# A change to a kernel

A Trainium2 kernel in raw Bass. Each change is traced through the code before it is run; then its result is given, and at the end why.

## The inputs

From the reference program:

~~~python
D_MODEL = 2048
BATCH = 1
SEQ = 256
DEPTH = 1
BLOCK = 128
N_BRANCH = 4
BRANCH_W = D_MODEL // 4
A_HEADS = 4
A_HD = BRANCH_W // (2 * A_HEADS)
B_WIDTH = BRANCH_W
B_BLOCKS = 8
B_CONV = 4
B_C = 8.0
C_HEADS = 4
C_HD = BRANCH_W // C_HEADS
D_HEADS = 8
D_KV = 2
D_GROUP = D_HEADS // D_KV
D_HD = BRANCH_W // D_HEADS
WINDOW = 128
D_FF = -(-8 * D_MODEL // (3 * 256)) * 256
IN_SIZES = (
    2 * A_HEADS * A_HD, 2 * A_HEADS * A_HD, 2 * A_HEADS * A_HD,
    B_WIDTH, B_WIDTH,
    C_HEADS * C_HD, C_HEADS * C_HD, C_HEADS * C_HD, C_HEADS,
    D_HEADS * D_HD, D_KV * D_HD, D_KV * D_HD,
    N_BRANCH * D_MODEL,
)
IN_COLS = sum(IN_SIZES)
RMS_EPS = 1e-6
NEG_INF = -1e30
BLK = 128
EPS = 1e-6
NEG = -1e30
TINY = 1e-30
FORCE = 1e4
A_DILATIONS = (1, 4, 16)
A_WINDOWS = (128, 512, 2048)
A_GROUPS = 3
A_HD_2 = 128
B_HEADS = 16
B_KV = 2
B_REP = B_HEADS // B_KV
B_HD = 64
CMP_LEN = 32
CMP_STRIDE = 16
CMP_HIDDEN = 128
SLC_LEN = 64
N_SEL = 16
WIN = 512
N_BRANCH_2 = 2
def setup_inputs(seed=0):
    out = dict(first_inputs(seed))
    for name, value in second_inputs(seed + 1).items():
        if name != "x":
            out[name + "_2"] = value
    return out
def setup_inputs(seed=0):
    import zlib
    import numpy as np
    out = dict(_drawn_inputs(seed))
    spreads = {}
    factors = {'b_gate': 5.916,
     'diff_lk1': 2.735,
     'diff_lq2': 2.823,
     'diff_subln': 3.683,
     'lru_ba': 8.0,
     'lru_bx': 8.0,
     'swa_sinks': 8.0,
     'norm_ffn': 2.813,
     'norm_mix_2': 6.435,
     'pe_cmp_k_2': 8.0,
     'norm_x_2': 8.0,
     'norm_mem_2': 8.0,
     'norm_ffn_2': 34.68,
     'norm_final_2': 32.313}
    for name, (base, spread) in spreads.items():
        noise = np.random.default_rng([zlib.crc32(name.encode()), seed]).standard_normal(out[name].shape)
        drawn = base * np.exp(spread * noise) if base else spread * noise
        out[name] = jnp.asarray(drawn.astype(out[name].dtype))
    for name, factor in factors.items():
        out[name] = (out[name] * factor).astype(out[name].dtype)
    return out
~~~

## The kernel

This version passes the check below. Parts that the changes do not touch are left out, as marked.

~~~python
from contextlib import ExitStack, contextmanager
from collections import defaultdict
import math
import numpy as np
import concourse.bass as bass
from concourse import mybir
F32 = mybir.dt.float32
BF16 = mybir.dt.bfloat16
F32R = mybir.dt.float32r
I32 = mybir.dt.int32
U32 = mybir.dt.uint32
ALU = mybir.AluOpType
ACT = mybir.ActivationFunctionType
AX = mybir.AxisListType
P = 128
D = 2048
T = 256
KC = D // P
# ... lines 19 to 26 left out
N_KEYS = 128
TOPK = 16
HALF = N_KEYS // 2
# ... lines 30 to 32 left out
for _name, _w in (
    ("norm_mix", KC), ("norm_ffn", KC), ("norm_final", KC), ("norm_mix_2", KC), ("norm_x_2", KC),
    ("norm_mem_2", KC), ("norm_ffn_2", KC), ("norm_final_2", KC), ("b_gate", 64), ("conv_w", 16),
# ... lines 36 to 45 left out
def weight_stream():
# ... lines 47 to 81 left out
    for half in range(2):
        e = half * HALF
        s.append((f"u{half}", HALF // 8, [("expert_u_2", e + k, 8, full) for k in range(8)]))
        rows(f"v{half}", "expert_v_2", e, HALF)
# ... lines 86 to 131 left out
LOOP_COUNTS = {
# ... lines 133 to 137 left out
    "PE v0": {"begun": 8, "got xkl_ready": 4},
# ... lines 139 to 141 left out
    "ACT ffn": {"hi": 8, "got land0": 1, "got land1": 1, "got land2": 1, "got land3": 1, "gate_ready": 2, "got scaled": 2},
# ... lines 143 to 145 left out
    "ACT v0": {"hi": 8, "got land0": 1, "got land1": 1, "got land2": 1, "got land3": 1, "xkh_ready": 4},
# ... lines 147 to 149 left out
    "DVE ffn": {"lo": 8, "got land0": 1, "got land1": 1, "got land2": 1, "got land3": 1, "got gate_ready": 2, "free_v0": 1, "free_v1": 1, "scaled": 2, "dve": 2, "free_v4": 1, "free_v5": 1},
# ... lines 151 to 153 left out
    "DVE v0": {"lo": 8, "got land0": 1, "got land1": 1, "got land2": 1, "got land3": 1, "xkl_ready": 4, "got xkh_ready": 4},
# ... lines 155 to 157 left out
def build(nc, dram, out):
# ... lines 159 to 162 left out
    with ctx:
        S = {}
# ... lines 165 to 177 left out
        sem("top_m", "top_e", "idx_ready", "lr_ready", "er_ready", "oh_ready", "g1_staged", "g1_out0", "g1_out1", "g1_in0", "g1_in1", "gbuf_free", "w1_free", "lam_a", "lam_b", "early_ready", "masks_free", "out_ready", "y_ready", "xkh_ready", "xkl_ready", "kv2_ready")
        sem("raw_hi", "raw_lo", "scaled", "sq_sum", "sq_added", "gains_ready", "spread", "a_ready", "gg_in", "rs_done", "nq_ready")
        def sb(name, shape, dt=F32):
            return ctx.enter_context(nc.sbuf_tensor(name, shape, dt))
        def place(name, rest, period):
            skip = (rest - nc.sbuf_base) % period
# ... lines 184 to 189 left out
        place("raw", 0, 128)
        xh, xl = x2[:, :, 0, :], x2[:, :, 1, :]
        raw = sb("raw", [P, RING, D])
        wh = sb("wh", [P, 4, HW], F32R)
        wl = sb("wl", [P, 4, HW], F32R)
        par = sb("par", [P, N_PARAMS])
        ident = sb("ident", [P, P])
        ones = sb("ones", [P, P])
        nd_causal = sb("nd_causal", [P, 2, T])
        nd_cmp = sb("nd_cmp", [P, 2, C_CMP])
# ... lines 200 to 206 stand in the diff
        small = sb("small", [P, 64])
        nmax = sb("nmax", [P, 8])
        ssum = sb("ssum", [P, 8])
        rinv = sb("rinv", [P, 8])
        arena0 = nc.sbuf_base + (192 - nc.sbuf_base) % 256
        arena_bytes = (nc.sbuf_usable_end - arena0) // 64 * 64 - 64
        def at(name, kb, shape, dt=F32):
            size = int(np.prod(shape[1:])) * (2 if dt == BF16 else 4)
            assert kb * 1024 + size <= arena_bytes, (name, kb, size, arena_bytes)
            return nc.alloc_sbuf_tensor_at(name, shape, dt, offset=arena0 + int(kb * 1024))
# ... lines 217 to 224 left out
        aa = at("aa", 16, [P, 4, T])
# ... lines 226 to 231 left out
        qs = at("qs", 48, [P, 3, T])
# ... lines 233 to 242 left out
        vt = at("vt", 80, [P, T])
# ... lines 244 to 275 left out
        memT = at("memT", 32, [P, KC, T])
        sq_m = [at("sq_m0", 0, [P, 8, T]), at("sq_m1", 58, [P, 8, T])]
        qx = at("qx", 48, [P, 4, T])
        vt2 = at("vt2", 81, [P, T])
        kx = at("kx", 56, [P, 4, T])
        vx = at("vx", 60, [P, 4, 2, P])
        yx = at("yx", 64, [P, 4, T])
        ag = at("ag", 0, [P, HALF, T])
        e1t = rstd
        e2t = at("e2t", 64, [P, T])
        g_t = at("g_t", 65, [P, T])
# ... lines 287 to 293 stand in the diff
        keysT = at("keysT", 82, [P, 2, P])
        qt = at("qt", 40, [P, 2, 2, T])
        svs = at("svs", 48, [P, 8, 4 * P])
        sv2 = at("sv2", 64, [P, 4, P])
        vtop = at("vtop", 66, [P, 4, TOPK])
        itop = at("itop", 66.25, [P, 4, TOPK], U32)
        itf = at("itf", 66.5, [P, 4, TOPK])
        ctop = at("ctop", 66.75, [P, 2, TOPK])
        cidx = at("cidx", 67, [P, 2, TOPK], U32)
        cij = at("cij", 67.25, [P, 2, 2, TOPK], U32)
# ... lines 304 to 328 left out
        ROUTE_ROW = 32
# ... lines 330 to 373 left out
        def _(pe):
# ... lines 375 to 402 left out
            def awake(n, b, row=xh[:, 15, :]):
                reserve(b)
                for _ in range(n):
                    mm(reg(b), row[:, 0:P], row, start=True, stop=True)
            def awake_till_std(count, row, b=7):
                awake(8, b, row)
                pe.wait_ge(S["rs_std"], count)
                awake(38, b, row)
            def tile_T(b, reader="a", x_h=xh, x_l=xl, spare=None, spare_at=1, between=None):
                reserve(b)
                o = reg(b)
                for kc0 in range(0, KC, 8):
                    if between is not None and kc0 == 8:
                        between()
                    j = high()
                    for kc in range(kc0, kc0 + 8):
                        quarter(kc)
                        c = slice(kc % 8 * P, (kc % 8 + 1) * P)
                        begin(mm(o, wh[:, j, c], x_h[:, kc, :], start=kc == 0, stop=False), kc % 8 == 0)
                        mm(o, wh[:, j, c], x_l[:, kc, :], start=False, stop=False)
                    if spare is not None and kc0 == 8 * spare_at:
                        reserve(spare)
                        wide(j, spare)
                    low()
                    for kc in range(kc0, kc0 + 8):
                        c = slice(kc % 8 * P, (kc % 8 + 1) * P)
                        m = mm(o, wl[:, j, c], x_h[:, kc, :], start=False, stop=kc == KC - 1)
                m.then_inc(*k.up(f"full_{reader}{b}"))
                fresh.clear()
            def tile_pair(banks, readers):
                reserve(*banks)
                base = k.at("begun")
                slot = [(k.n["begun"] + u) % 4 for u in range(4)]
                for q in range(4):
                    pe.wait_ge(*k.next("raw_hi"))
                    for t, b in enumerate(banks):
                        u = 2 * t + q // 2
                        if q % 2 == 0:
                            pe.wait_ge(S["hi"], base + u + 1)
                            pe.wait_ge(S["lo"], base + u + 1)
                        for kc in range(4 * q, 4 * q + 4):
                            c = slice(kc % 8 * P, (kc % 8 + 1) * P)
                            begin(mm(reg(b), wh[:, slot[u], c], xh[:, kc, :], start=kc == 0, stop=False), kc == 0 and t == 0)
                            mm(reg(b), wl[:, slot[u], c], xh[:, kc, :], start=False, stop=False)
                for q in range(4):
                    pe.wait_ge(*k.next("raw_lo"))
                    for t, b in enumerate(banks):
                        u = 2 * t + q // 2
                        for kc in range(4 * q, 4 * q + 4):
                            c = slice(kc % 8 * P, (kc % 8 + 1) * P)
                            m = mm(reg(b), wh[:, slot[u], c], xl[:, kc, :], start=False, stop=kc == KC - 1)
                            begin(m, (t, kc) in ((1, 4), (1, 12), (1, 13)))
                        if q == 3:
                            m.then_inc(*k.up(f"full_{readers[t]}{b}"))
            def turn_V(taken, b, vt=vt):
                reserve(taken, b)
                for i in range(2):
                    m = nc.tensor.transpose(ps[:, b, i * P:(i + 1) * P], vt[:, i * P:(i + 1) * P], ident[:])
                m.then_inc(*k.up(f"full_a{b}"))
            def parts_T(parts, spare=None):
                kc = 0
                for b, y0, nk in parts:
                    reserve(b)
                    o = reg(b)
                    for n in range(nk):
# ... lines 468 to 472 left out
                        if spare is not None and kc == 1:
                            reserve(spare)
                            wide(j, spare)
# ... lines 476 to 480 left out
            def fill_mix(n, q, spare=None):
                if q == 0:
                    pe.wait_ge(S["y_ready"], {1: 4, 0: 8, 2: 12, 3: 16}[n])
                parts_T([(b, Y_AT[n], 4) for b in mix_banks(n, q)], spare)
# ... lines 485 to 508 left out
            def residual(name, n):
                rows(True, False)
                rows(False, False)
                if n > 4:
                    with k.loop(name, pe, n // 4 - 1):
                        for _ in range(4):
                            rows(False, False)
                rows(False, False)
                rows(False, True)
# ... lines 518 to 548 left out
            def staged(*banks):
                reserve(*banks)
# ... lines 551 to 597 left out
            for h in range(4):
# ... lines 599 to 604 left out
                turn_V(0, 4)
                tile_T(0)
                fill_gate(4 * h)
                staged(0)
                for m in range(2):
                    qk(2 + m, qs[:, 0], ks[:, 0], 64 * m, 64 * m + 64)
# ... lines 611 to 615 left out
                staged(2, 4)
# ... lines 617 to 628 left out
            for h in range(4):
# ... lines 630 to 634 left out
                turn_V(0, 4)
# ... lines 636 to 647 left out
                staged(0)
                pe.wait_ge(*k.next("cum_ready"))
                qk(2, qs[:, 0], ks[:, 0], more=less_cum)
# ... lines 651 to 655 left out
                staged(2, 4)
# ... lines 657 to 661 left out
            for pair in range(4):
                tile_T(0)
                if pair == 0:
                    turn_V(1, 4)
                fill_gate(4 * pair)
                staged(0)
                for hh in range(2):
                    qk(2 + hh, qs[:, 0], ks[:, 1 + pair // 2], 64 * hh, 64 * hh + 64)
# ... lines 670 to 674 left out
                staged(2, 3, 4)
# ... lines 676 to 694 left out
            residual("out", KC)
            marks["ffn"] = k.n["full_v4"], k.n["full_v5"]
            tile_pair((2, 3), "vv")
            tile_T(6, "v")
            tile_T(7, "v", spare=0, between=lambda: sum_added(1, 1))
# ... lines 700 to 704 left out
            residual("down", FT)
# ... lines 706 to 717 left out
            def dil_values(hh):
                staged(7, 3, 4)
                reserve(6)
                for g in range(3):
                    m = pv_T(ps[:, 6, 0:T], lambda kt: vs[:, 3 * hh + g, kt, :], g, g == 0, g == 2)
                m.then_inc(*k.up("full_v6"))
            for n in range(12):
                h, g = n // 3, n % 3
                if n:
                    tile_T(n % 2)
# ... lines 728 to 743 stand in the diff
            marks["last_scores"] = k.n["full_v4"]
            tile_T(1)
            tile_T(0)
            dil_turn()
            tile_T(1)
            dil_values(1)
            turn_V(0, 5)
            tile_T(0)
            tile_T(1)
            turn_V(0, 5)
# ... lines 754 to 797 left out
            for pair in range(8):
# ... lines 799 to 805 left out
                staged(0)
                reserve(6, 7)
                for hh in range(2):
                    for i in range(2):
                        m = mm(ps[:, 6 + hh, i * 16:i * 16 + C_CMP], qs[64 * hh:64 * hh + 64, 0, i * P:(i + 1) * P],
                               kcd[64 * hh:64 * hh + 64, g, 0:C_CMP], start=True, stop=True)
                    m.then_inc(*k.up(f"full_v{6 + hh}"))
                for hh in range(2):
                    for br in range(2):
                        qk(2 + 2 * hh + br, qs[:, 0], kd[:, br, g], 64 * hh, 64 * hh + 64)
# ... lines 816 to 829 left out
            staged(2, 3, 4, 5, 7)
# ... lines 831 to 834 left out
                marks["up_b", u] = k.n[f"full_v{UP_BANKS[u % 2][1]}"]
            pe.wait_ge(S["y_ready"], 28)
            k.n["got y_ready"] = 28
            fill_up(0)
            fill_up(1)
            tile_T(1)
            tile_T(0)
            fill_up(2)
            tile_T(1)
            tile_T(0)
# ... lines 845 to 853 stand in the diff
            tile_T(1)
            sum_quarter(7, tmp, 9)
            tile_T(0)
            tile_T(1)
            tile_T(0)
            tile_T(1)
            turn_V(0, 7)
            normed_x()
            tile_T(0, "a", yh, yl)
            turn_V(1, 7, vt2)
# ... lines 864 to 867 left out
            def cross_values(pair):
                staged(2 + 2 * pair, 3 + 2 * pair, 7, 2)
# ... lines 870 to 878 left out
            staged(1)
# ... lines 880 to 884 left out
            staged(1)
# ... lines 886 to 888 left out
            turn_V(0, 7)
            pe.wait_ge(*k.next("normed"))
            turn_probs([2, 3], 4)
            turn_V(1, 2, vt2)
            cross_values(1)
            awake(12, 0)
            residual("xo", 4)
# ... lines 896 to 898 left out
            def keys_of(h):
                reserve(2)
                for i in range(2):
                    for side in range(2):
                        c = (2 * i + side) * P
                        m = mm(ps[:, 2, c:c + P], qt[:, h % 2, side, i * P:(i + 1) * P], keysT[:, side, :],
                               start=True, stop=True)
                m.then_inc(*k.up("full_a2"))
                marks["keys", h] = k.n["full_a2"]
            def route(n):
                b = 2 + n % 4
                pe.wait_ge(*k.next("oh_ready"))
                pe.wait_ge(*k.next("lr_ready"))
                reserve(b)
                for s in range(4):
                    m = mm(ps[:, b, s * P:(s + 1) * P], oh_l[:, n % 2, s, :], oh_g[:, n % 2, s, :], start=True, stop=True)
                    if s == 2:
# ... lines 916 to 928 stand in the diff
                if c == ROUTE_ROW - 2:
                    pe.wait_ge(*k.next("idx_ready"))
                    for n, src in enumerate((etab[:, :, 0, :], etab[:, :, 1, :], wts[:])):
                        reserve(3 + n)
# ... lines 933 to 942 stand in the diff
            with k.loop("u1", pe, 7):
                for b in range(8):
                    tile_T(b % 2)
            residual("v1", HALF)
            sum_squares()
        @block.scalar
        def _(act):
            k = Counts("ACT", S, found)
            f = nc.scalar.activation
            def own():
                act.wait_ge(*k.own())
            def take(b):
                act.wait_ge(S[f"full_a{b}"], k.at(f"free_a{b}", 1))
            def flag(key):
                own()
                f(small[:, 60:61], ones[:, 0:1], ACT.Copy).then_inc(*k.up(key))
            def half(free=False, width=HW):
                u = k.n["hi"]
                ring = u // 2 % RING
                if u % 2 == 0:
                    act.wait_ge(*k.next(f"land{ring}", 16))
                if not free and u >= 4:
                    hold(act, S["begun"], k.at("hi", -2))
                c = u % 2 * HW
                f(wh[:, u % 4, 0:width], raw[:, ring, c:c + width], ACT.Copy).then_inc(*k.up("hi"))
            def split(free=False, width=HW):
                half()
                half(free, width)
            def done(b, meanwhile=None):
                half()
                if meanwhile is not None:
                    meanwhile()
                take(b)
                half(True)
# ... lines 977 to 996 left out
            def early_rows(src):
                act.wait_ge(*k.next("early_ready"))
                for j in range(2):
                    xsplit(src, j, k.at("hi", -4))
            def residual(src, name, n, more=True, between=None, early=False):
                act.wait_ge(*k.next("src_ready"))
                if not early:
                    for j in range(2):
                        xsplit(src, j, k.at("hi", -4))
                if between is not None:
                    for j in range(n - 4):
                        split()
                        xsplit(src, 2 + j, k.at("hi", -3))
                        between(j)
                elif n > 4:
                    with k.loop(name, act, n // 4 - 1) as i:
                        for j in range(4):
                            split()
                            xsplit(src, i * 4 + (2 + j), k.at("hi", -3))
                for j in range(2):
                    split()
                    xsplit(src, n - 2 + j, k.at("hi", -3))
                if more:
                    split()
            def norm(src, arrived=None, parts=True, hi="raw_hi"):
                for q in range(4):
# ... lines 1023 to 1025 left out
                    elif q < len(arrived):
# ... lines 1027 to 1037 left out
            def evac(b, dst, scale=None):
                take(b)
                src = ps[:, b, 0:T]
                if scale is None:
                    f(dst, src, ACT.Copy).then_inc(*k.up(f"free_a{b}"))
                else:
                    f(dst, src, ACT.Copy, scale=scale).then_inc(*k.up(f"free_a{b}"))
# ... lines 1045 to 1054 left out
            def probs_out(maps, n_blocks=3, banks=(2, 3, 4, 5)):
                for m in maps:
                    b = banks[m]
                    take(b)
# ... lines 1059 to 1079 left out
            def lru_gate(ct):
                act.wait_ge(*k.next("gg_in"))
                f(gg[:, ct, :], gg[:, ct, :], ACT.Gelu_apprx_tanh).then_inc(*k.up("act"))
                for b, dst, bias in ((2, rr, "ba"), (3, ii, "bx")):
                    take(b)
# ... lines 1085 to 1098 left out
            def lru_decays():
                act.wait_ge(*k.next("lam_b"))
                own()
                for ct in range(4):
                    f(aa[:, ct, :], rr[:, ct, :], ACT.Exp, scale=small[:, ct:ct + 1]).then_inc(*k.up("act"))
# ... lines 1104 to 1115 left out
            for h in range(4):
                done(0)
                evac(0, vt[:])
# ... lines 1119 to 1121 left out
                evac(1, qs[:, 0], 64.0 ** -0.5)
                evac(4, flat(vs[:, h % 2]))
# ... lines 1124 to 1126 left out
                evac(0, ks[:, 0])
# ... lines 1128 to 1134 left out
            for h in range(4):
# ... lines 1136 to 1138 left out
                evac(0, vt[:])
                if h == 0:
                    take(7)
                    f(narrow[0:4, :], ps[0:4, 7, 0:T], ACT.Copy).then_inc(*k.up("free_a7"))
                done(1)
                evac(1, qs[:, 0], 128.0 ** -0.5)
                evac(4, flat(vs[:, h % 2]))
# ... lines 1146 to 1153 left out
                evac(0, ks[:, 0])
# ... lines 1155 to 1166 left out
            evac(1, vt[:])
# ... lines 1168 to 1174 left out
            for pair in range(4):
                done(0)
                evac(0, qs[:, 0], 64.0 ** -0.5)
                if pair == 0:
                    evac(4, flat(vs[:, 0]))
# ... lines 1180 to 1184 left out
            for q in range(4):
                for t in range(4):
                    gate(3, 4 * q + t)
                if q == 3:
                    early_rows(mix1)
# ... lines 1190 to 1199 left out
            residual(mix1, "out", KC, early=True)
# ... lines 1201 to 1213 left out
            for n in range(2):
                act.wait_ge(*k.next("scaled"))
                silu(n)
            def unit_turn(i, last=False):
                for n in range(2):
                    half()
                    act.wait_ge(*k.next("scaled"))
                    half(True)
                    silu(n)
                    if last and n == 1:
                        early_rows(hidT)
# ... lines 1225 to 1228 left out
            residual(hidT, "down", FT, early=True)
# ... lines 1230 to 1237 left out
            act.wait_ge(*k.next("rs_var"))
            f(r_one[64:128], r_one[0:64], ACT.Sqrt).then_inc(*k.up("act"))
            own()
            f(r_one[0:64], r_one[0:64], ACT.Sqrt).then_inc(*k.up("rs_std"))
            for q in range(4):
                c = slice(4 * q, 4 * q + 4)
                act.wait_ge(*k.next("tmp_ready"))
                f(xh[:, c, :], tmp[:, c, :], ACT.Copy).then_inc(*k.up("raw_hi"))
            def dil_exps():
                act.wait_ge(*k.next("scored"))
# ... lines 1248 to 1261 stand in the diff
            def spread(b, dst):
                for g in range(2):
                    for h in range(2):
                        last = f(dst[64 * h:64 * h + 64, g, :], ps[64 * g:64 * g + 64, b, 0:T], ACT.Copy)
                        last.then_inc(*k.up(f"free_a{b}" if g + h == 2 else "act"))
            done(0)
            act.wait_ge(S["full_v4"], marks["last_scores"])
            spread(0, kcx[:, 0])
            dil_exps()
            done(1)
# ... lines 1272 to 1276 left out
            evac(0, vt[:])
# ... lines 1278 to 1280 left out
            evac(5, flat(vs[:, 0]))
            done(0)
            evac(0, vt[:])
            done(1)
            spread(1, kd[:, 1])
            evac(5, flat(vs[:, 1]))
            def gate_of(dst, b):
                f(dst, ps[:, b, 0:T], ACT.Sigmoid).then_inc(*k.up(f"free_a{b}"))
            def hidden(kv):
                take(5)
                f(hid_c[:, kv, :], ps[:, 5, 0:2 * C_CMP], ACT.Gelu_apprx_tanh).then_inc(*k.up("free_a5"))
                flag("cmp_hid")
            take(7)
# ... lines 1294 to 1297 left out
            take(7)
# ... lines 1299 to 1308 left out
            def nsa_out():
                probs_out([0, 1, 2, 3])
                take(7)
# ... lines 1312 to 1319 left out
            for pair in range(8):
                done(0)
                evac(0, qs[:, 0], 64.0 ** -0.5)
# ... lines 1323 to 1329 left out
                take(0)
# ... lines 1331 to 1366 left out
                c = slice(4 * q, 4 * q + 4)
                act.wait_ge(*k.next("tmp_ready"))
                f(dst[:, c, :], tmp[:, c, :], ACT.Copy).then_inc(*k.up("xh_ready"))
            for j in (14, 15):
                done(1 - j % 2)
                gate_of(gate_b(j), 1 - j % 2)
                if j == 14:
                    act.wait_ge(S["mem_in"], 16)
                for q in (2 * j - 28, 2 * j - 27):
                    squared(q, memT, sq_m[q // 2])
# ... lines 1377 to 1383 stand in the diff
                up_done(u)
            def memory_high(row):
                if row in (1, 3, 5, 7):
                    high_part(row // 2, xh)
            residual(mix2, "out2", KC, between=memory_high, early=True)
            for q in range(4):
                act.wait_ge(*k.next("h_ready"))
                squared(q, hT, tmp[:, 8 * (q // 2):8 * (q // 2) + 8, :])
            split(True)
# ... lines 1393 to 1396 left out
            evac(0, kx[:, 0])
            done(1)
            evac(1, kx[:, 1])
            deviation()
            done(0)
            evac(0, kx[:, 2])
            done(1)
            evac(1, kx[:, 3])
            high_part(0, yh)
            done(0)
            evac(0, vt[:])
            high_part(1, yh)
            done(1)
            evac(1, vt2[:])
            high_part(2, yh)
            evac(7, flat(vx[:, 0]))
            high_part(3, yh)
            done(0)
            evac(0, qx[:, 0], 128.0 ** -0.5)
            evac(7, flat(vx[:, 1]))
            done(1)
            evac(1, qx[:, 1], 128.0 ** -0.5)
            done(0)
            evac(0, qx[:, 2], 128.0 ** -0.5)
            done(1, lambda: head_exps(0))
            evac(1, qx[:, 3], 128.0 ** -0.5)
            done(0)
            evac(0, vt[:])
            probs_out([0, 1], 4)
            done(1, lambda: head_exps(2))
            evac(1, vt2[:])
            evac(7, flat(vx[:, 2]))
            probs_out([2, 3], 4)
            evac(2, flat(vx[:, 3]))
            residual(yx, "xo", 4)
            norm(hT)
            def keys_out(h):
                take(2)
# ... lines 1435 to 1442 stand in the diff
                act.wait_ge(*k.next("er_ready"))
                for s in range(4):
                    o = oh_g[:, n % 2, s, :]
                    f(o, o, ACT.Copy, scale=g_t[:, 4 * n + s:4 * n + s + 1]).then_inc(*k.up("act" if s < 3 else "lr_ready"))
            def stage_out(n):
                b, turn = 2 + n % 4, n // 4
                if n % 4 == 0 and turn >= 2:
                    act.wait_ge(S[f"g1_out{turn % 2}"], 16 * (turn // 2))
                act.wait_ge(S[f"free_v{b}"], marks["route", n])
                take(b)
                f(stage[:, turn % 2, :, 4 * (n % 4):4 * (n % 4) + 4],
                  ps[:, b, :].rearrange("p (s e) -> p e s", s=4)[:, HALF:2 * HALF, :], ACT.Copy)\
                    .then_inc(*k.up(f"free_a{b}"))
                if n % 4 == 3:
                    flag("g1_staged")
            for c in range(ROUTE_ROW):
                b = c % 2
                done(b)
                f(ag[:, c, :], ps[:, b, 0:T], ACT.Gelu_apprx_tanh).then_inc(*k.up(f"free_a{b}"))
                if c == 0:
                    keys_out(7)
                if c == ROUTE_ROW - 3:
                    act.wait_ge(*k.next("top_m"))
                    f(wts[:], wts[:], ACT.Exp).then_inc(*k.up("top_e"))
            flag("a_ready")
            weigh_hots(0)
            weigh_hots(1)
# ... lines 1470 to 1486 stand in the diff
            for turn in range(2):
                act.wait_ge(S[f"g1_out{turn}"], 16 * 8)
            def gated_rows(last=False):
                for j in range(8):
                    b = j % 2
                    if last and j == 7:
                        early_rows(ag)
                    done(b)
                    act.wait_ge(*k.next("gate_free"))
# ... lines 1496 to 1500 left out
            residual(ag, "v1", HALF, more=False, early=True)
            norm(hT, parts=False)
        @block.vector
        def _(dve):
# ... lines 1505 to 1508 left out
            def take(b):
                dve.wait_ge(S[f"full_v{b}"], k.at(f"free_v{b}", 1))
            def flag(key):
                own()
                v.memset(small[:, 63:64], 0.0).then_inc(*k.up(key))
# ... lines 1514 to 1516 left out
            def half(width=HW):
                u = k.n["lo"]
                ring = u // 2 % RING
                if u % 2 == 0:
                    dve.wait_ge(*k.next(f"land{ring}", 16))
                dve.wait_ge(S["hi"], k.at("lo", 1))
                c = u % 2 * HW
                v.tensor_tensor(wl[:, u % 4, 0:width], raw[:, ring, c:c + width], wh[:, u % 4, 0:width].bitcast(F32),
                                ALU.subtract).then_inc(*k.up("lo"))
            def split(width=HW):
                half()
                half(width)
# ... lines 1529 to 1533 left out
            def early_rows(src):
                for j in range(2):
                    xsplit(src, j)
            def residual(src, name, n, more=True, between=None, early=False, halves=()):
                flag("src_ready")
                if not early:
                    for j in range(2):
                        xsplit(src, j)
                if between is not None:
                    for j in range(n - 4):
                        split()
                        xsplit(src, 2 + j)
                        between(j)
                elif n > 4:
                    with k.loop(name, dve, n // 4 - 1) as i:
                        for j in range(4):
                            split()
                            xsplit(src, i * 4 + (2 + j))
                for j in range(2):
                    split()
                    xsplit(src, n - 2 + j)
                if more:
                    split()
                for b in range(8):
                    take(b)
                    h = hT[:, 2 * b:2 * b + 2, :]
                    v.tensor_tensor(h, h, ps[:, b, :].rearrange("p (a t) -> p a t", a=2),
                                    ALU.add).then_inc(*k.up(f"free_v{b}"))
                    if b % 2:
                        flag("h_ready")
                    if b in halves:
                        half()
            def norm(src, gain, dst=None, each=None, hi="raw_hi", lo="raw_lo"):
                if dst is None and hi == "raw_hi":
                    split()
                take(0)
# ... lines 1570 to 1579 left out
                for q in range(4):
# ... lines 1581 to 1588 left out
                    elif dst is src:
# ... lines 1590 to 1597 left out
            def score(m, mask, slope_col):
                take(2 + m)
# ... lines 1600 to 1609 left out
            def take_y(b, n, lo=0):
                take(b)
# ... lines 1612 to 1642 left out
            def conv(ct):
                b = 4 * (ct % 2)
                take(b)
# ... lines 1646 to 1654 left out
                                       ALU.mult, ALU.add).then_inc(*k.up("conv_ready"))
            def gate_row(ct):
                b = 4 * (ct % 2) + 1
                take(b)
                v.tensor_tensor(gg[:, ct, :], ps[:, b, 0:T], rstd[:], ALU.mult).then_inc(*k.up(f"free_v{b}"))
                flag("gg_in")
            split()
            split()
            take(7)
            v.tensor_scalar(rstd[:], ps[:, 7, 0:T], 1.0 / D, EPS, ALU.mult, ALU.add).then_inc(*k.up("free_v7"))
# ... lines 1665 to 1673 stand in the diff
                split()
                gate_row(ct)
                if ct < 3:
                    for q in (2 * ct - 2, 2 * ct - 1):
                        dve.wait_ge(*k.next("xh_ready"))
                        for kc in range(4 * q, 4 * q + 4):
                            v.scalar_tensor_tensor(xl[:, kc, :], nq[q % 2][:, kc % 4, :], p_col("norm_mix", kc),
                                                   xh[:, kc, :].bitcast(F32), ALU.mult, ALU.subtract)                                .then_inc(*k.up("dve" if kc % 4 < 3 else "xl_ready"))
            def lru_input():
                dve.wait_ge(*k.next("lru_exp"))
                step(v.tensor_tensor(ii[:], ii[:], xc[:], ALU.mult))
                step(v.tensor_tensor(rr[:], aa[:], aa[:], ALU.mult))
                v.scalar_tensor_tensor(rr[:], rr[:], 1.0, tt[:], ALU.add, ALU.mult).then_inc(*k.up("lru_m"))
            def lru_scan():
                dve.wait_ge(*k.next("lru_s"))
                step(v.tensor_tensor(ii[:], ii[:], rr[:], ALU.mult))
                for ct in range(4):
                    v.tensor_tensor_scan(hs[:, ct, :], aa[:, ct, :], ii[:, ct, :], 0.0, ALU.mult,
# ... lines 1692 to 1704 left out
            def mix_in(n, q, meanwhile=None):
# ... lines 1706 to 1708 left out
                if last:
                    early_rows(mix1)
# ... lines 1711 to 1713 left out
                for t, b in enumerate(mix_banks(n, q)):
                    j = 4 * q + t
                    o = mix1[:, j, :] if n == 1 else mtmp1[:]
                    take(b)
# ... lines 1718 to 1725 left out
            def diff_end(h):
                take(6)
# ... lines 1728 to 1739 left out
            def diff_scores(h):
                for m in range(2):
                    score(m, nd_causal[:], slope(SLOPE_A + h))
# ... lines 1743 to 1767 left out
            def fox_scores(h):
                take(2)
# ... lines 1770 to 1779 left out
            for h in range(4):
# ... lines 1781 to 1788 left out
                if h == 0:
                    take(7)
# ... lines 1791 to 1807 left out
                if h == 0:
                    take(7)
# ... lines 1810 to 1841 left out
            for q in range(4):
                if q == 3:
                    flag("early_ready")
# ... lines 1845 to 1856 left out
            def scaled(b, dst):
                take(b)
                v.tensor_tensor(dst, ps[:, b, 0:T], rstd[:], ALU.mult).then_inc(*k.up(f"free_v{b}"))
            residual(mix1, "out", KC, early=True, halves=(3, 7))
# ... lines 1861 to 1871 left out
            take(1)
# ... lines 1873 to 1876 left out
            for n in range(2):
                scaled(2 + 4 * n, gs[:, n, :])
                flag("scaled")
            half()
            for n in range(2):
                scaled(3 + 4 * n, hidT[:, n, :])
# ... lines 1883 to 1886 left out
            def unit_turn(i, last=False):
                for n in range(2):
                    half()
                    scaled(n, gs[:, n, :])
                    flag("scaled")
                    half()
                    half()
                    if last and n == 1:
                        early_rows(hidT)
# ... lines 1896 to 1898 left out
                    scaled(4 + n, hid)
# ... lines 1900 to 1907 left out
            flag("early_ready")
# ... lines 1909 to 1914 left out
            residual(hidT, "down", FT, early=True)
            flag("w1_free")
            split()
            take(0)
# ... lines 1919 to 2004 left out
            take(2)
# ... lines 2006 to 2008 left out
            take(3)
# ... lines 2010 to 2021 left out
            def nsa_scores(pair):
                for hh in range(2):
                    take(6 + hh)
# ... lines 2025 to 2028 left out
                for hh in range(2):
                    for br in range(2):
                        score(2 * hh + br, nd_causal[:], slope(2 * pair + hh + SLOPE_B))
# ... lines 2032 to 2055 left out
            def mixed_a(a):
                dve.wait_ge(*k.next("gate_ready"))
                for t in range(4):
                    b, m = 2 + t, mix2[:, 4 * a + t, :]
                    take(b)
                    v.tensor_tensor(m, reg(b), m, ALU.mult).then_inc(*k.up(f"free_v{b}"))
            def mixed_b(u):
                dve.wait_ge(*k.next("gate_ready"))
                for t, b in enumerate(UP_BANKS[u % 2]):
                    j = 2 * u + t
                    take(b)
# ... lines 2067 to 2098 left out
            def variance():
                take(7)
                v.tensor_scalar(rstd[:], ps[:, 7, 0:T], 1.0 / D, EPS, ALU.mult, ALU.add).then_inc(*k.up("free_v7"))
                flag("rs_var")
            def inverse():
                dve.wait_ge(*k.next("rs_std"))
                step(v.reciprocal(rstd[:], rstd[:]))
            def scaled(q, src, gain):
                for kc in range(4 * q, 4 * q + 4):
                    v.scalar_tensor_tensor(tmp[:, kc, :], src[:, kc, :], p_col(gain, kc), rstd[:],
                                           ALU.mult, ALU.mult).then_inc(*k.up("dve"))
                flag("tmp_ready")
            def low_part(q, hi, lo):
                c = slice(4 * q, 4 * q + 4)
                dve.wait_ge(*k.next("xh_ready"))
# ... lines 2114 to 2120 stand in the diff
                    half()
                    mixed_b(u)
                    half()
# ... lines 2124 to 2140 stand in the diff
            variance()
            split()
            inverse()
            scaled(0, hT, "norm_x_2")
            split()
            scaled(1, hT, "norm_x_2")
            low_part(0, yh, yl)
            split()
            scaled(2, hT, "norm_x_2")
            low_part(1, yh, yl)
            scaled(3, hT, "norm_x_2")
# ... lines 2152 to 2157 left out
            def cross_scored(pair):
                for m in (2 * pair, 2 * pair + 1):
                    take(2 + m)
# ... lines 2161 to 2170 left out
            def cross_out(pair):
                take(6)
# ... lines 2173 to 2185 left out
            residual(yx, "xo", 4)
# ... lines 2187 to 2215 left out
            def search(part, h):
# ... lines 2217 to 2220 left out
                elif part == 1:
                    without8(sv, sv2, vtop, itop, 4)
                elif part == 2:
                    next8(sv2, vtop, itop, 4)
                elif part == 3:
# ... lines 2226 to 2229 left out
                elif part == 4:
                    without8(cand, cand2, ctop, cidx, 2)
                elif part == 5:
# ... lines 2233 to 2239 left out
                elif part == 6:
# ... lines 2241 to 2257 left out
            def weigh(n, rows):
                b = 2 + n % 4
                take(b)
                g = ps[:, b, :].rearrange("p (s e) -> p e s", s=4)
                a = ag[:, 0:rows, 4 * n:4 * n + 4]
                v.tensor_tensor(a, a, g[:, 0:rows, :], ALU.mult).then_inc(*k.up("dve"))
                v.tensor_copy(ag[:, rows:HALF, 4 * n:4 * n + 4], g[:, rows:HALF, :]).then_inc(*k.up(f"free_v{b}"))
# ... lines 2265 to 2272 left out
            for c in range(ROUTE_ROW):
                split()
                if c < ROUTE_ROW - 4:
                    searches(c + 12)
                elif c == ROUTE_ROW - 4:
                    flag("top_m")
                elif c == ROUTE_ROW - 3:
                    dve.wait_ge(*k.next("top_e"))
                    for i in range(2):
                        row = wts[:, i, :].rearrange("p (h s) -> p h s", s=TOPK)
                        total = small[:, 20 + 8 * i:28 + 8 * i]
                        step(v.tensor_reduce(total, row, AX.X, ALU.add))
                        step(v.reciprocal(total, total))
                        step(v.tensor_tensor(row, row, total.unsqueeze(2).to_broadcast([P, 8, TOPK]), ALU.mult))
                    flag("idx_ready")
                elif c == ROUTE_ROW - 1:
                    for n, dst in enumerate((e1t, e2t, g_t)):
                        take(3 + n)
                        v.tensor_copy(dst[:], ps[:, 3 + n, 0:T]).then_inc(*k.up(f"free_v{3 + n}"))
                    own()
                    one_hots(0)
                    one_hots(1)
            dve.wait_ge(*k.next("a_ready"))
            for b in range(2):
                flag("gate_free")
# ... lines 2298 to 2314 stand in the diff
                    b = j % 2
                    half()
                    if last and j == 15:
                        early_rows(ag)
                    half()
                    if j % 8 == 0:
                        dve.wait_ge(*k.next(f"g1_in{j // 8}", 16))
                    dve.wait_ge(*k.next("gate_ready"))
                    a = dyn(ag, i * 16 + j).rearrange("p (k t) -> p k t", t=16)
                    v.tensor_tensor(a, gt3[:, b, :].rearrange("p (k t) -> p k t", t=16),
# ... lines 2325 to 2330 left out
            flag("early_ready")
            gated_rows(3, True)
            residual(ag, "v1", HALF, more=False, early=True)
            norm(hT, "norm_final_2", tmp, "out_ready")
        @block.gpsimd
        def _(pool):
# ... lines 2337 to 2348 left out
            g.iota(nd_causal[:], dist, base=0, channel_multiplier=-1,
                   allow_small_or_imprecise_dtypes=True).then_inc(*k.up("pool"))
            select(nd_causal[:], NEG, 0, [[P, 2], [-1, T]], 1)
# ... lines 2352 to 2372 left out
            pool.wait_ge(S["rs_done"], 1)
# ... lines 2374 to 2393 left out
            g.dma_start(memT[:], dram["mem"]).then_inc(S["mem_in"], 16)
# ... lines 2395 to 2416 left out
def layout(x):
# ... lines 2418 to 2455 left out
    def row(v):
# ... lines 2457 to 2461 left out
    parts = {
        "norm_mix": col(x["norm_mix"][0]), "norm_ffn": col(x["norm_ffn"][0]), "norm_final": col(x["norm_final"]),
        "norm_mix_2": col(x["norm_mix_2"][0]), "norm_x_2": col(x["norm_x_2"][0]),
        "norm_mem_2": col(x["norm_mem_2"][0]), "norm_ffn_2": col(x["norm_ffn_2"][0]),
        "norm_final_2": col(x["norm_final_2"]), "b_gate": col(x["b_gate"][0]),
        "conv_w": col(x["lru_conv_w"][0].reshape(-1)), "conv_b": col(x["lru_conv_b"][0]), "ba": col(x["lru_ba"][0]),
        "bx": col(x["lru_bx"][0]), "lambda": col(x["lru_lambda"][0]), "fox_b_f": row(x["fox_b_f"][0]),
        "sinks": row(x["swa_sinks"][0]), "subln": row(x["diff_subln"][0]), "lq1": row(x["diff_lq1"][0]),
        "lk1": row(x["diff_lk1"][0]), "lq2": row(x["diff_lq2"][0]), "lk2": row(x["diff_lk2"][0]),
        "pe_k": pe_cols(x["pe_cmp_k_2"][0]), "pe_v": pe_cols(x["pe_cmp_v_2"][0]),
        "slopes": row(np.concatenate([alibi(4), alibi(8), alibi(12), alibi(16)])),
# ... lines 2473 to 2487 left out
~~~

## The check

Each version is built for the chip and then run in the instruction-level simulator with its race detector on. The run must end, and the outputs must be finite and agree with the reference within bounds. A version can fail by a data race, a semaphore race, a deadlock, NaN or inf, wrong values, a read of memory that it has not written, or a refusal by the build. The simulator fills memory that was never written with NaN and refuses most reads of bytes that still belong to an earlier tile.

## Change 1, to the kernel above

~~~diff
--- before.py
+++ after.py
@@ -200,7 +200,6 @@
         ok_cmp = sb("ok_cmp", [P, 2, C_CMP])
         iota = sb("iota", [P, P])
         place("xk", 64, 128)
-        xk0 = nc.sbuf_base
         xkh = sb("xkh", [P, 2, T], F32R)
         xkl = sb("xkl", [P, 2, T], F32R)
         rstd = sb("rstd", [P, T])
@@ -287,7 +286,7 @@
         oh_l = at("oh_l", 66, [P, 2, 4, P])
         oh_g = at("oh_g", 70, [P, 2, 4, P])
         stage = at("stage", 74, [P, 2, HALF, 16])
-        gt_row = nc.alloc_sbuf_tensor_at("gt_row", [P, 2, T], F32, offset=xk0)
+        gt_row = nd_causal
         gbuf = at("gbuf", 64, [P, 2, 16, P])
         gt3 = at("gt3", 80, [P, 2, T])
         g1 = nc.dram_tensor("g1", (16, P, HALF * 16), F32, kind="Internal").ap()
@@ -728,16 +727,18 @@
                 if h and g == 1:
                     dil_turn()
                 if n:
-                    staged(1 - n % 2)
+                    staged(*((0, 3) if n == 1 else (1 - n % 2,)))
                     qk(2 + (n - 1) % 3, qs[:, (n - 1) % 3], ks[:, (n - 1) % 3])
                 if n:
                     tile_T(1 - n % 2)
                 else:
-                    tile_pair((0, 1), "aa")
+                    tile_pair((2, 3), "aa")
+                    tile_T(0)
                 if h and g == 1:
                     dil_values((h - 1) % 2)
-                turn_V(n % 2, 5)
-                tile_T(n % 2)
+                turn_V(n % 2 if n else 2, 5)
+                if n:
+                    tile_T(n % 2)
             tile_T(0)
             staged(1)
             qk(4, qs[:, 2], ks[:, 2])
@@ -845,9 +846,8 @@
             fill_up(3)
             for u in range(4, 8):
                 fill_up(u)
-                if u == 4:
+                if u == 5:
                     sum_quarter(7, sq_m[0], 6)
-            awake(22, 6)
             residual("out2", KC)
             normed_x()
             tile_T(0)
@@ -916,13 +916,18 @@
                         m.then_inc(*k.up(f"full_a{b}"))
                 m.then_inc(*k.up(f"full_v{b}"))
                 marks["route", n] = k.n[f"full_v{b}"]
-            tile_pair((0, 1), "aa")
+            tile_pair((4, 5), "aa")
             for h in range(1, 8):
                 tile_T(0, spare=7 if h == 1 else None)
                 tile_T(1)
+                if h == 1:
+                    staged(4, 5)
                 keys_of(h - 1)
             for c in range(HALF):
-                tile_T(c % 2, spare=7 if c == 1 else None)
+                def routes():
+                    for t in range(2):
+                        route(2 * (c - ROUTE_ROW) + t)
+                tile_T(c % 2, spare=7 if c == 1 else None, between=routes if c == HALF - 1 else None)
                 if c == 0:
                     staged(1)
                     keys_of(7)
@@ -933,10 +938,8 @@
                         for i in range(2):
                             m = nc.tensor.transpose(ps[:, 3 + n, i * P:(i + 1) * P], src[:, i, :], ident[:])
                         m.then_inc(*k.up(f"full_v{3 + n}"))
-                if c >= ROUTE_ROW:
-                    for t in range(2):
-                        route(2 * (c - ROUTE_ROW) + t)
-            awake(24, 7)
+                if ROUTE_ROW <= c < HALF - 1:
+                    routes()
             residual("v0", HALF)
             for b in range(8):
                 tile_T(b % 2, spare=None if b else 7)
@@ -1248,14 +1251,15 @@
                 exps([0, 1, 2], joint=True)
             for n in range(12):
                 h, g = n // 3, n % 3
-                done(n % 2)
-                evac(n % 2, vt[:])
+                b_v, b_q = (n % 2, 1 - n % 2) if n else (2, 3)
+                done(b_v)
+                evac(b_v, vt[:])
                 if h and g == 0:
                     dil_exps()
                 if h and g == 1:
                     probs_out([0, 1, 2], banks=(7, 3, 4))
-                done(1 - n % 2)
-                evac(1 - n % 2, qs[:, g], 128.0 ** -0.5)
+                done(b_q)
+                evac(b_q, qs[:, g], 128.0 ** -0.5)
                 evac(5, flat(vs[:, 3 * (h % 2) + g]))
                 done(n % 2)
                 evac(n % 2, ks[:, g])
@@ -1377,7 +1381,7 @@
             flag("gate_ready")
             up_done(3)
             for u in range(4, 8):
-                if u == 5:
+                if u == 6:
                     deviation()
                 if u == 7:
                     early_rows(mix2)
@@ -1435,8 +1439,9 @@
                 f(svs[:, h, :], ps[:, 2, :], ACT.Copy).then_inc(*k.up("free_a2"))
             for h in range(8):
                 for side in range(2):
-                    done(side)
-                    evac(side, qt[:, h % 2, side])
+                    b = side if h else 4 + side
+                    done(b)
+                    evac(b, qt[:, h % 2, side])
                 if h:
                     keys_out(h - 1)
             def weigh_hots(n):
@@ -1470,17 +1475,25 @@
             for c in range(ROUTE_ROW, HALF):
                 i, b = c - ROUTE_ROW, c % 2
                 t = 8 * (i + 1)
-                done(b)
+                if c == HALF - 1:
+                    half()
+                    for n in (2 * i, 2 * i + 1):
+                        stage_out(n)
+                    early_rows(ag)
+                    take(b)
+                    half(True)
+                else:
+                    done(b)
                 act.wait_ge(*k.next("gate_free"))
                 f(gt_row[:, b, 0:t], ps[:, b, 0:t], ACT.Gelu_apprx_tanh).then_inc(*k.up("act" if t < T else f"free_a{b}"))
                 if t < T:
                     f(ag[:, c, t:T], ps[:, b, t:T], ACT.Gelu_apprx_tanh).then_inc(*k.up(f"free_a{b}"))
                 flag("gate_ready")
-                for n in (2 * i, 2 * i + 1):
-                    stage_out(n)
-                    if n + 2 < 64:
+                if c < HALF - 1:
+                    for n in (2 * i, 2 * i + 1):
+                        stage_out(n)
                         weigh_hots(n + 2)
-            residual(ag, "v0", HALF)
+            residual(ag, "v0", HALF, early=True)
             for q in range(4):
                 act.wait_ge(*k.next("h_ready"))
             split(True)
@@ -1665,9 +1678,9 @@
             flag("rs_var")
             dve.wait_ge(*k.next("rs_std"))
             step(v.reciprocal(rstd[:], rstd[:]))
-            flag("rs_done")
             conv(0)
             gate_row(0)
+            flag("rs_done")
             for ct in range(1, 4):
                 split()
                 conv(ct)
@@ -2114,7 +2127,8 @@
                 v.tensor_tensor(lo[:, c, :], tmp[:, c, :], hi[:, c, :].bitcast(F32),
                                 ALU.subtract).then_inc(*k.up("xl_ready"))
             for u in range(3, 8):
-                if u == 5:
+                if u == 6:
+                    flag("early_ready")
                     variance()
                 if u == 7:
                     early_rows(mix2)
@@ -2124,17 +2138,13 @@
                 else:
                     split()
                     mixed_b(u)
-                if u == 6:
-                    flag("early_ready")
-                if u == 5:
-                    inverse()
-                if u >= 5:
-                    scaled(u - 5, memT, "norm_mem_2")
             def memory_low(row):
                 if row == 0:
-                    scaled(3, memT, "norm_mem_2")
-                elif row in (2, 4, 6, 8):
+                    inverse()
+                if row in (2, 4, 6, 8):
                     low_part(row // 2 - 1, xh, xl)
+                if row in (0, 2, 4, 6):
+                    scaled(row // 2, memT, "norm_mem_2")
             residual(mix2, "out2", KC, between=memory_low, early=True)
             split()
             split()
@@ -2298,17 +2308,23 @@
             for c in range(ROUTE_ROW, HALF):
                 i = c - ROUTE_ROW
                 t = 8 * (i + 1)
-                split()
+                half()
+                if c < HALF - 1:
+                    half()
                 for n in (2 * i, 2 * i + 1):
                     weigh(n, c)
                     if n + 2 < 64:
                         one_hots(n + 2)
+                if c == HALF - 1:
+                    flag("early_ready")
+                    early_rows(ag)
+                    half()
                 dve.wait_ge(*k.next("gate_ready"))
                 own()
                 v.tensor_tensor(ag[:, c, 0:t], ag[:, c, 0:t], gt_row[:, c % 2, 0:t], ALU.mult).then_inc(*k.up("gate_free"))
             for b in range(2):
                 flag("gbuf_free")
-            residual(ag, "v0", HALF)
+            residual(ag, "v0", HALF, early=True)
             split()
             def gated_rows(i, last=False):
                 for j in range(16):
~~~

### Trace

1. The hunks, in order.
 - `xk0` goes; `gt_row` changes from an alias at `xk0` (over `xkh`) to `nd_causal`, [P, 2, T] F32.
 - PE dilated loop: at n = 0 `tile_pair((2, 3), "aa")`, `tile_T(0)`, `turn_V(2, 5)`; at n = 1 `staged(0, 3)`.
 - PE memory sum: `sum_quarter(7, sq_m[0], 6)` moves from u = 4 to u = 5; `awake(22, 6)` goes.
 - PE keys: `tile_pair((4, 5), "aa")` and `staged(4, 5)`; the last two routes go inside the last `tile_T`; `awake(24, 7)` goes.
 - ACT: banks 2, 3 at n = 0; `deviation()` at u = 6; banks 4, 5 at h = 0; c = 63 reordered with `early_rows(ag)`.
 - DVE: `rs_done` after `conv(0)` and `gate_row(0)`; variance and `early_ready` at u = 6; `inverse` and all `scaled` inside `memory_low`; c = 63 reordered.

2. `gt_row`. Does anything still need `nd_causal`? The printed readers are `diff_scores` and `nsa_scores`, on DVE, and its writers are the pool's iota and `select` at the start. The first `gt_row` write is ACT's Gelu at c = 32 of the expert loop. Before it ACT waits on full and free counts that chain through DVE's out2, xo and routing work, all later in DVE order than `nsa_scores`. Shape and dtype match the old alias. The move also matters for c = 63, because `early_rows(ag)` now writes `xkh` while `gt_row` is live. With the old alias that would collide; here the buffers are apart.

3. Dilated n = 0. PE raises full_a2, full_a3, then full_a0 from `tile_T(0)`, then runs `turn_V(2, 5)`. ACT runs done(2), evac to vt, done(3), evac to qs, evac(5), done(0), evac to ks. Can ACT block in evac(5) while PE needs halves for `tile_T(0)`? Count relative halves: 0 to 3 serve the pair. done(2) makes 4 and 5, done(3) makes 6 and 7, all before evac(5). `tile_T(0)` consumes 4 and 5, so PE reaches `turn_V`. Half 6 holds for begun 4, which `tile_pair` supplies at (1, 13). Half 8, in done(0), holds for begun 6, raised at the second half of `tile_T(0)`. No cycle.

4. Does the transpose read vt too early? `reserve(taken, b)` with taken = 2 waits for bank 2's release, raised by `evac(2, vt)`. The next vt write is n = 1, after `evac(5)` has waited on full_a5. At n = 1 `qk(2, qs[:, 0], ks[:, 0])` needs qs (bank 3) and ks (bank 0): `staged(0, 3)` waits for both. Formerly qs came from bank 1 and `tile_T(1)` reserved that; the added 3 replaces it. Bank 2 takes scores only after vt is evacuated. The body of `reserve` is not printed; other printed uses mix readers on one bank, such as `probs_out` and `score` on bank 2.

5. Keys. At h = 0 ACT evacuates banks 4 and 5 to qt[:, 0]. PE runs tiles 0 and 1 of h = 1, then `staged(4, 5)`, then `keys_of(0)`. At h = 2 `tile_T(0)` and `tile_T(1)` reserve banks 0 and 1, covering qt[:, 1] for `keys_of(1)`. qt[:, 0] is rewritten at h = 2, after `keys_out(0)` took bank 2 at h = 1. This closes.

6. Memory sum. PE order: fill_up(5), sum in bank 7, fill_up(6). DVE: mixed_b(5), then at u = 6 the flag and `variance()`, which takes bank 7. ACT: up_done(5), then deviation at u = 6. Whether or not UP_BANKS[1] holds bank 7, DVE's takes follow PE's order. ACT's wait for rs_var needs DVE past mixed_b(5), whose gate ACT has already raised. `early_ready` is now flagged before mixed_b(6); rows 0 and 1 of mix2 are j = 0 and 1, finished at u = 0. ACT's `early_rows(mix2)` at u = 7 is therefore safe.

7. Rows of out2, between(j) for j = 0 to 11. DVE row 0: inverse, scaled(0). ACT row 1: high_part(0) waits tmp_ready. DVE row 2: low_part(0) waits xh_ready, then scaled(1). ACT row 3: high(1). DVE row 4: low(1), scaled(2). ACT row 5: high(2). DVE row 6: low(2), scaled(3). ACT row 7: high(3). DVE row 8: low(3). Does each wait point backwards? DVE's xsplit of row 4 waits for ACT at j = 2, past ACT's between(1), which needs only DVE row 0. ACT j = 3 needs DVE j = 2, which needs ACT j = 1 and ACT's xsplit at j = 2. No cycle. `inverse` awaits rs_std from ACT's u = 6 and uses `step`. The tmp quarters are disjoint, and ACT's later `squared` into tmp waits for h_ready, after low_part(3) in DVE order.

8. `rs_done`. Could `conv(0)` need what the pool does after it? conv(0) takes bank 0 and gate_row(0) bank 1. DVE has four splits before them, eight halves, enough for the first two tiles; rstd is already inverted. The next xh_ready wait is at ct = 1, after the flag. Some ACT and PE lines here are left out; the printed ones show no cycle. The flag includes `own()`, so the pool sees a finished rstd.

9. c = 63, PE. `between` runs at kc0 = 8, before `high()`. route(62) uses bank 4 and route(63) bank 5, last used by 58 and 59. Their weighted hots come from c = 62, where n = 60, 61 give n + 2 = 62, 63. The removed `n + 2 < 64` is redundant for c < 63. The accumulation in bank 1 is interrupted, but the routes' start flags clear bits in banks 4 and 5 only; the Trainium skill's PSUM page confines a clear to the output's bank and quadrants.

10. c = 63, ACT against DVE. ACT's first half holds for the second half of tile 63 to have begun, which follows the routes. Do the routes need that half? They need hots and free banks from c ≤ 62, so no. DVE then: half, weigh(62), weigh(63), flag early_ready, early_rows, half, gate_ready. ACT: half, stage_out(62), stage_out(63), early_rows, take(1), half(True), gate_free, Gelu, gate_ready. stage_out waits free_v from weigh, which needs only the first half. ACT's early_rows needs early_ready, raised before DVE waits for the second half. Had DVE kept `split()`, its second half would have waited on ACT behind early_ready; it was divided to avoid this. No cycle.

11. Are ag rows 0 and 1 final? weigh(63) covers columns 252 to 255 of rows 0 to 62, and the flag's `own()` closes it. The remaining gate multiplication touches row 63 only (t = 256). The residual reads row 63 after src_ready, flagged after that multiplication. The xk wait at hi - 4 asks for relative begun 131 - 4 = 127, below the 128 of tile 63. Loop counts per pass of "v0" are unchanged: early rows sit outside the loop, which stays 15 trips of 4.

12. Removed `awake` calls only reserve a bank and write discarded products with no increment; no wait goes with them. No new operand form appears, and SBUF does not grow.

13. No fault stands. The riskiest new access is `early_rows(ag)` at c = 63 beside the unfinished gate; DVE's `flag("early_ready")` after both weighs, and the separate `nd_causal` buffer, close it. The residue is in left-out lines (`reserve`, `xsplit`, the start of ACT). The forecast is a pass.

Verdict before the run: it passes the check (chance of passing: 80 in 100).

### Result

The version passed the check.

## Why change 1 passed

A near version failed with a data race:

~~~text
RaceCondition: Single-core race (core 0)
READ(qt_126) without proper synchronization with prior op WRITE(qt_126) which is Activation instruction #1547, but this READ is only synchronized with Activation instructions through #1546.
Prior Instruction I-26220 : ACT Activation wait:S[full_a5]>=26 out=[dt.float32@qt_126_set+256:[[1024, 128], [1, 256]]] in=[dt.float32@ps_set+2560:[[4096, 128], [1, 256]], 0, 1, 0] func=ActivationFunctionType.Copy  update:S[free_a5]++1
[cut]
~~~

From that version to this one:

~~~diff
--- before.py
+++ after.py
@@ -728,5 +728,5 @@
                     dil_turn()
                 if n:
-                    staged(1 - n % 2)
+                    staged(*((0, 3) if n == 1 else (1 - n % 2,)))
                     qk(2 + (n - 1) % 3, qs[:, (n - 1) % 3], ks[:, (n - 1) % 3])
                 if n:
@@ -921,4 +921,6 @@
                 tile_T(0, spare=7 if h == 1 else None)
                 tile_T(1)
+                if h == 1:
+                    staged(4, 5)
                 keys_of(h - 1)
             for c in range(HALF):
~~~

The change moves the first query tiles into fresh banks: `tile_pair((4, 5), "aa")` on PE, and `b = side if h else 4 + side` on ACT, which evacuates banks 4 and 5 into `qt[:, 0]`. `keys_of(0)` then reads both sides of `qt[:, 0]`. Before the change those tiles sat in banks 0 and 1, and the h = 1 calls `tile_T(0)` and `tile_T(1)` reserved the same banks, so PE had already waited for both evacuations. With banks 4 and 5 that wait is gone: the h = 1 tiles reserve banks 0 and 1, and bank 7 through `spare=7`, but not 4 or 5. `staged(4, 5)` at h = 1 puts it back.

The near version lacks that line. Its message names a READ of `qt_126` against ACT I-26220, which reads `ps_set+2560` (bank 5), writes `qt_126_set+256` (side 1 of slot 0) and does `S[free_a5]++1`. The reader was synchronized only through ACT #1546, the write is #1547: PE had not waited for the bank 5 release. The reader is not named; `keys_of(0)` is the likely one.

The near version also lacks the 3 in `staged(*((0, 3) if n == 1 else ...))`, which guards `qs[:, 0]` from bank 3. No message shows that one, and it was not run alone. `staged(0)` already waits for `evac(0, ks[:, 0])`, which ACT issues after `evac(3, qs[:, 0])`, and the message counts ACT instructions in order, so a race there is not established. The deciding rule, that PE must wait for ACT's write before reading it, comes from the message and the code; the Trainium overview page also says engines synchronize only through semaphores.

On a chip. No chip run of this version is shown, and a pass in the simulator leaves that open.

The trace in hindsight. The forecast was right. Step 5 decides it, with `staged(4, 5)` before `keys_of(0)`, and step 4 checks the wait on bank 3 in the same way, though no failure shows that it was needed. The last step names `early_rows(ag)` as the riskiest access, while the near version broke at `qt`, already closed in step 5. Step 12 is false in "Removed `awake` calls only reserve a bank ... no wait goes with them": `awake` calls `reserve(b)`, and that can itself be a wait, as it is here on bank 6. The pass settles, for the simulator, that nothing relied on it. Steps 4, 8 and 11 leaned on left-out lines (`reserve`, early lines of ACT and PE, `xsplit`); the pass settles those doubts as well, again for the simulator only.

To carry over. When tiles move to other PSUM banks, list each SBUF buffer that the old bank's later reserve guarded implicitly, and check that the consumer now waits on the new bank's release, or on a later release by the engine that wrote the buffer, before reading it.
